# A change to a kernel

A Trainium2 kernel in raw Bass. Each change is traced through the code before it is run; then its result is given, and at the end why.

## The inputs

From the reference program:

~~~python
D_MODEL = 1024
BATCH = 1
SEQ = 512
DEPTH = 2
GRID_W = 64
CTX_LEN = 256
HEAD_DIM = 64
A_HEADS = 8
A_KV_HEADS = 2
A_GROUP = A_HEADS // A_KV_HEADS
A_BLOCK = 128
ROPE_THETA = 10000.0
B_HEADS = 8
NA_ROWS = 8
NA_COLS = 16
C_GROUPS = 4
C_GROUP_W = 128
BRANCH_W = 512
N_BRANCH = 3
D_FF = -(-8 * D_MODEL // (3 * 256)) * 256
IN_SIZES = (A_HEADS * HEAD_DIM, A_KV_HEADS * HEAD_DIM, A_KV_HEADS * HEAD_DIM,
            B_HEADS * HEAD_DIM, B_HEADS * HEAD_DIM, B_HEADS * HEAD_DIM,
            C_GROUPS * C_GROUP_W, N_BRANCH * D_MODEL)
IN_SPLITS = tuple(sum(IN_SIZES[:i + 1]) for i in range(len(IN_SIZES) - 1))
D_IN = sum(IN_SIZES)
DEEPNORM_ALPHA = (2.0 * DEPTH) ** 0.25
DEEPNORM_BETA = (8.0 * DEPTH) ** -0.25
LN_EPS = 1e-6
RMS_EPS = 1e-6
kernel_name = 'hybrid_gqa_natten_fnet_dit_block'
_drawn_inputs = setup_inputs
def setup_inputs(seed: int = 0) -> dict:
    key = jax.random.key(seed)
    ks = jax.random.split(key, 18)
    def nrm(k, shape, s):
        return jax.random.normal(k, shape, jnp.float32) * s
    D = D_MODEL
    return {
        'x': nrm(ks[0], (BATCH, SEQ, D), 1.0),
        'c': nrm(ks[1], (BATCH, D), 1.0),
        'ctx': nrm(ks[2], (BATCH, CTX_LEN, D), 1.0),
        'c_ctx': nrm(ks[3], (D,), 1.0),
        'w_ada': nrm(ks[4], (DEPTH, D, 6 * D), 0.5 * D ** -0.5),
        'b_ada': nrm(ks[5], (DEPTH, 6 * D), 0.02),
        'w_in': nrm(ks[6], (DEPTH, D, D_IN), D ** -0.5),
        'q_norm': 1.0 + nrm(ks[7], (DEPTH, HEAD_DIM), 0.02),
        'k_norm': 1.0 + nrm(ks[8], (DEPTH, HEAD_DIM), 0.02),
        'rpb': nrm(ks[9], (DEPTH, B_HEADS, 2 * NA_ROWS - 1, 2 * NA_COLS - 1), 0.2),
        'w_branch': nrm(ks[10], (DEPTH, N_BRANCH, BRANCH_W, D), BRANCH_W ** -0.5),
        'w_out': nrm(ks[11], (DEPTH, D, D), D ** -0.5 * DEEPNORM_BETA),
        'ln1_g': 1.0 + nrm(ks[12], (DEPTH, D), 0.02),
        'ln1_b': nrm(ks[13], (DEPTH, D), 0.02),
        'w_gu': nrm(ks[14], (DEPTH, D, 2 * D_FF), D ** -0.5),
        'w_down': nrm(ks[15], (DEPTH, D_FF, D), D_FF ** -0.5 * DEEPNORM_BETA),
        'ln2_g': 1.0 + nrm(ks[16], (DEPTH, D), 0.02),
        'ln2_b': nrm(ks[17], (DEPTH, D), 0.02),
    }
def setup_inputs(seed=0):
    import zlib
    import numpy as np
    out = dict(_drawn_inputs(seed))
    spreads = {}
    factors = {'ctx': 7.433,
     'c_ctx': 3.058,
     'b_ada': 5.739,
     'q_norm': 27.648,
     'k_norm': 26.454,
     'rpb': 24.152}
    for name, (base, spread) in spreads.items():
        noise = np.random.default_rng([zlib.crc32(name.encode()), seed]).standard_normal(out[name].shape)
        drawn = base * np.exp(spread * noise) if base else spread * noise
        out[name] = __import__('jax').numpy.asarray(drawn.astype(out[name].dtype))
    for name, factor in factors.items():
        out[name] = (out[name] * factor).astype(out[name].dtype)
    return out
~~~

## The kernel

This version passes the check below. Parts that the changes do not touch are left out, as marked.

~~~python
import concourse.bass as bass
from concourse import mybir
import math
import numpy as np
F32 = mybir.dt.float32
F32R = mybir.dt.float32r
I32 = mybir.dt.int32
ALU = mybir.AluOpType
ACT = mybir.ActivationFunctionType
AX = mybir.AxisListType
DEPTH = 2
D = 1024
LAT, CTX = 512, 256
P = 128
KD = D // P
LT, CT = LAT // P, CTX // P
ALLT = LT + CT
TOK = LAT + CTX
HALF = TOK // 2
HD = 64
# ... lines 21 to 25 left out
D_FF = 2816
FF = D_FF // P
UNIT = 8
HALF_UNIT = UNIT * P // 2
PARTS = ((0, 8), (8, 6), (14, 8))
# ... lines 31 to 42 left out
ADA_UNITS = 6 * D // P
ADA_SLOTS = 3
ORDER = (((0, 1), (3, 2), (4, 5)), ((0, 1), (2, 3), (4, 5)))
FILLS = 8
KEY_COPIES = 2 * 16
FILL_STEPS = 3 * KD
# ... lines 49 to 57 left out
MERGE_B_UNITS = (1, 2, 0, 3, 4, 5, 6, 7, 8, 9)
# ... lines 59 to 69 stand in the diff
FIRST_COLS = 5
FIRST_BY_ACT = (0, 3)
FIRST_STEPS = 12
FIRST_EVACS = KB + KB // 2
# ... lines 74 to 79 stand in the diff
ROPE_STEPS = ROTATE_STEPS + 3 + 2 * ALLT
# ... lines 81 to 83 left out
    def __init__(self, kind, layer, tiles, unit, units, part=None):
        self.kind, self.layer, self.tiles, self.unit, self.units, self.part = kind, layer, tiles, unit, units, part
        self.width = tiles * P
        self.first, self.chunks = 0, 0
        self.groups = ()
        self.at = {}
def plan():
    phases, unit = [], 0
    def add(kind, layer, tiles, units=0, part=None):
# ... lines 93 to 98 left out
    def add_part(name, layer, part, lead=0):
        first, chunks = PARTS[part]
# ... lines 101 to 115 left out
    for layer in range(DEPTH):
# ... lines 117 to 135 left out
    for ph in phases:
        ph.at = dict(counts)
# ... lines 138 to 144 left out
def linear_unit(ph, n):
# ... lines 146 to 151 stand in the diff
    return 3 * g + i if len(ph.groups[0]) < 4 else ph.groups[g][i]
# ... lines 153 to 162 left out
def increments(ph):
# ... lines 164 to 170 left out
        last, n = ends(ph), len(ph.groups)
# ... lines 172 to 201 left out
    if k == "attention":
        pairs = t // 2
        n, turns = HEADS * pairs, len(turn_order(ph))
        return {"part_folded": 2 * HEADS * ph.part, "scored": 2 * n, "max_part": 2 * n, "max_ready": 2 * n, "probs": 2 * n, "inverse": 2 * n, "p_ready": 2 * n,
# ... lines 206 to 211 stand in the diff
    if k == "down":
        return {"summed": KD}
    raise ValueError(k)
def build(nc, x_in, ctx_in, cond, cond_cols, w_first, w_ada, b_ada, stream, qk_gain, norm_rows, bias, ident_in,
          rope_in, dft_ch, dft_lat, dft_ctx, scratch, cond_scratch, out):
    phases, n_units = plan()
    base = (nc.sbuf_base + 63) // 64 * 64
    end = nc.sbuf_top
    cursor = [base]
    def sb(name, shape, dtype=F32, at=None):
        size = (2 if dtype == mybir.dt.bfloat16 else 4) * int(np.prod(shape[1:]))
        if at is None:
            at = cursor[0]
            cursor[0] += (size + 63) // 64 * 64
        assert at + size <= end, (name, at + size - end)
        return nc.alloc_sbuf_tensor_at(name, shape, dtype, offset=at)
    K = 1024
    raw = sb("raw", [P, 2, UNIT * P])
    w_hi = sb("w_hi", [P, 2, UNIT * P], F32R)
    w_lo = sb("w_lo", [P, 2, UNIT * P], F32R)
    h_hi = sb("h_hi", [P, KD, TOK], F32R)
    H_LO = cursor[0]
    h_lo_at = cursor[0]
    h_lo = sb("h_lo", [P, KD, TOK], F32R)
    ACC = cursor[0]
# ... lines 237 to 239 left out
    mods = sb("mods", [P, DEPTH * ADA_UNITS, 2])
    mods_v = mods[:, :, :].rearrange("p (l s k) c -> p l s k c", l=DEPTH, s=6)
    ada_bias = sb("ada_bias", [P, DEPTH * ADA_UNITS])
# ... lines 243 to 258 left out
    R = cursor[0]
# ... lines 260 to 297 left out
    xr = sb("xr", [P, ALLT, D], at=R + 72 * K)
    hid_hi = sb("hid_hi", [P, 8, TOK], F32R, at=R + 24 * K)
# ... lines 300 to 309 stand in the diff
    first_cond = sb("first_cond", [P, 2, D], at=R + 64 * K)
    first_ada = sb("first_ada", [P, 2 * (KD - FIRST_COLS), D], at=ACC)
# ... lines 312 to 314 left out
    ps = nc.alloc_psum_tensor("ps", [P, 8, 512], F32)
    def span(bank, width, start=0):
        n = (start + width + 511) // 512
        return ps[:, bank:bank + n, :].rearrange("p a b -> p (a b)")[:, start:start + width]
    def pair_out(c, part, run):
        first, _, count = run
        return o_sb[:, c, part, QUERY_START * first:QUERY_START * (first + count)]
    def pair_sum(branch, j, run):
        _, first, count = run
# ... lines 324 to 327 left out
    def product(bank, width, rows=slice(0, P)):
        return ps[rows, bank:bank + 2, 0:HALF] if width > LAT else ps[rows, bank, 0:width]
    def halves(cols, width):
        return cols.rearrange("p (a b) -> p a b", b=HALF) if width > LAT else cols
# ... lines 332 to 345 left out
    def S(name):
        if name not in sems:
            sems[name] = nc.alloc_semaphore(name)
        return sems[name]
    raw_ready = [[nc.alloc_semaphore(f"raw_ready{s}{half}") for half in range(2)] for s in range(2)]
# ... lines 351 to 355 left out
    def after(ph, n=1):
        return phases[phases.index(ph) + n]
    PRIMED = ("gated", "branch_read", "merged", "projected", "silu", "hidden", "summed", "added",
              "evacuated", "ada_used")
    def at(ph, name):
        return ph.at.get(name, 0) + (PRIME if name in PRIMED else 0)
    def wait(eng, name, count):
        if count > 0:
            eng.wait_ge(S(name), count)
# ... lines 365 to 370 stand in the diff
    block = nc.Block()
    with block:
        @block.sync
# ... lines 374 to 380 stand in the diff
            def load_ada(kind, first, count):
                for u in range(first, first + count):
                    if u - ADA_SLOTS >= ADA_FIRST:
                        sp.wait_ge(S("ada_used"), PRIME - ADA_FIRST + u - ADA_SLOTS + 1)
# ... lines 385 to 395 left out
            def load_rows(ph, u):
                step = u - ph.unit
                if step == 3:
                    sp.wait_ge(S("merged"), at(ph, "merged"))
                    if at(ph, "shifted"):
# ... lines 401 to 407 stand in the diff
                for g, first in enumerate((4, 10)):
                    i = step - first
                    if 0 <= i < len(ph.groups[g]):
# ... lines 411 to 438 stand in the diff
            def load_first(k):
                sp.dma_start(first_raw[k][:, :, :].rearrange("p a b -> p (a b)"), w_first[k, :, :]).then_inc(first_ready[k], 16)
# ... lines 441 to 446 left out
            for t in range(ALLT):
                src = x_in[t * P:(t + 1) * P, :] if t < LT else ctx_in[(t - LT) * P:(t - LT + 1) * P, :]
# ... lines 449 to 458 left out
            for u in range(n_units):
# ... lines 460 to 466 stand in the diff
                if u >= 2:
# ... lines 468 to 474 stand in the diff
                    nc.gpsimd.tensor_tensor(w_lo[:, u % 2, cols], raw[:, u % 2, cols], w_hi[:, u % 2, cols].bitcast(F32),
                                            ALU.subtract).then_inc(S("lo_made"), 1)
# ... lines 477 to 527 left out
        def _(act):
# ... lines 529 to 537 left out
            def split(u, s):
                for half in range(2):
# ... lines 540 to 545 stand in the diff
                if use:
                    use()
                if not isinstance(u, int) or u + 2 < n_units:
                    split(u + 2, s)
# ... lines 550 to 727 left out
            def piece(ph, what, h, part):
# ... lines 729 to 731 left out
                for x in range(2):
                    rows = slice(HD * x, HD * x + HD)
                    if what == "q":
                        dst, src = q_st[0][h][x][rows, a:b], ps[rows, turn_bank(ph, order), 0:b - a]
                    else:
                        dst, src = k_hh[0][rows, h, a:b], ps[HD * h:HD * h + HD, turn_bank(ph, order), 0:b - a]
                    last = nc.scalar.activation(dst, src, ACT.Copy)
                last.then_inc(S("hi_out"), 1)
            def merge_c(ph):
                nxt = after(ph)
                for n in range(12):
                    c = 2 * (n // 3) + n % 3
                    def use():
                        act.wait_ge(S("merged"), at(ph, "merged") + c - 3)
# ... lines 746 to 753 stand in the diff
            def merge_a(ph):
# ... lines 755 to 895 left out
            def bridge(ph):
# ... lines 897 to 985 left out
                else:
# ... lines 987 to 992 left out
                    applied(ph, 1)
# ... lines 994 to 1000 stand in the diff
                            act.wait_ge(S("hidden"), at(ph, "hidden") + 2 * i + c - 1)
                            nc.scalar.activation(halves(silu_g[:, c, 0:ph.width], ph.width), product(chunk_bank(ph, c), ph.width), ACT.Silu
                                                 ).then_inc(S("silu"), 1)
# ... lines 1004 to 1009 stand in the diff
            for ph in phases:
                {"first_norm": first_norm, "modulate": modulate, "fourier_in": fourier_in, "tokens_a": tokens_a,
# ... lines 1012 to 1014 left out
        def _(dve):
            prime(dve, ("branch_read", "merged", "hidden", "summed", "added", "ada_used"))
# ... lines 1017 to 1023 stand in the diff
                            dve.wait_ge(S("ada_half"), u + 1 - ADA_FIRST)
                        nc.vector.scalar_tensor_tensor(
                            ada_unused[kind][:, :], ada_raw[kind][:, u % ADA_SLOTS, :], 1.0, ada_cond[kind][:, c, :],
                            ALU.mult, ALU.mult, accum_out=mods[:, u:u + 1, c]).then_inc(S(done), 1)
            def ada_three(kind, n):
# ... lines 1029 to 1036 stand in the diff
                count = [start]
                def step(*instructions):
                    for instruction in instructions:
                        count[0] += 1
                        instruction.then_inc(S(name), 1)
                    dve.wait_ge(S(name), count[0])
                return step
# ... lines 1044 to 1145 left out
                    nc.vector.tensor_copy(h_hi[:, k, a:b], turned_columns(ph, k, 0, b - a)).then_inc(S("h_hi"), 1)
# ... lines 1147 to 1205 left out
                        nc.vector.tensor_copy(h_hi[:, k, a:b], some).then_inc(S("h_hi"), 1)
                        dve.wait_ge(S("h_hi"), at(ph, "h_hi") + n)
                        nc.vector.tensor_tensor(h_lo[:, k, a:b], some, h_hi[:, k, a:b].bitcast(F32), ALU.subtract).then_inc(S("h_lo"), 1)
# ... lines 1209 to 1214 left out
            def heads_view(ph, a, t):
# ... lines 1216 to 1227 stand in the diff
                sums = var_s[:, :].rearrange("p (t h) -> p t h", t=ALLT)
                step(nc.vector.memset(var_s[:, :], 1.0))
                dve.wait_ge(S("rope_loaded"), 16 * (ph.layer + 1))
                for n, (g, scale) in enumerate(((0, QSCALE), (1, QSCALE), (2, 1.0), (3, 1.0))):
                    last = nc.vector.scalar_tensor_tensor(
                        rope_g[:, n, :, :], rope[:, n % 2, :, :], scale,
                        gain[:, ph.layer, g, :].unsqueeze(1).broadcast_to([P, ALLT, HD]), ALU.mult, ALU.mult)
                step(last)
# ... lines 1236 to 1241 stand in the diff
                    sq, _ = heads_view(ph, rope_t[t % 2][:, :], t)
# ... lines 1243 to 1248 left out
            def piece(ph, what, h, part):
# ... lines 1250 to 1252 left out
                for x in range(2):
                    rows, other = slice(HD * x, HD * x + HD), slice(HD * (1 - x), HD * (2 - x))
# ... lines 1255 to 1282 left out
                            def of(v, q):
                                return v.rearrange("p h (a q d) -> p h a q d", a=2, q=2)[:, :, :, q, :]
# ... lines 1285 to 1312 left out
            def merge_c(ph):
                w = ph.width
                def pair(chunk, c):
# ... lines 1316 to 1318 left out
                        dve.wait_ge(S("unit_done"), ph.unit + 3 * (c // 2) + 3)
# ... lines 1320 to 1340 stand in the diff
                nc.vector.tensor_tensor(halves(gate, w), halves(gate, w), product(bank, w), ALU.mult).then_inc(S("branch_read"), 1)
# ... lines 1342 to 1516 left out
            def chunk_of_hidden(ph, n, c, count, a, b, bank, wide, gate=silu_g):
                w = b - a
                hi = hid_hi[:, bass.ds(n, 1), a:b].rearrange("p a b -> p (a b)")
                lo = hid_lo[:, bass.ds(n, 1), a:b].rearrange("p a b -> p (a b)")
                up = product(bank, w) if wide else ps[:, bank, 0:w]
                def shaped(x):
                    return halves(x, w) if wide else x
                dve.wait_ge(S("silu"), at(ph, "silu") + count + 1)
                nc.vector.tensor_tensor(up, shaped(gate[:, c % 2, 0:w]), up, ALU.mult).then_inc(S("hidden"), 1)
                dve.wait_ge(S("hidden"), at(ph, "hidden") + count + 1)
                nc.vector.tensor_copy(shaped(hi), up).then_inc(S("hidden_hi"), 1)
                dve.wait_ge(S("hidden_hi"), at(ph, "hidden_hi") + count + 1)
                nc.vector.tensor_tensor(shaped(lo), up, shaped(hi.bitcast(F32)), ALU.subtract).then_inc(S("hidden_lo"), 1)
# ... lines 1530 to 1536 left out
            def bridge(ph):
# ... lines 1538 to 1603 left out
                affine(ph, 1)
# ... lines 1605 to 1611 stand in the diff
                    dve.wait_ge(S("cond_loaded"), 32 + 16 * (len(ADA_WINDOWS) + 1))
# ... lines 1613 to 1643 stand in the diff
                    with dve.Fori(0, KD // DOWN_BANKS) as i:
                        several(i, False)
# ... lines 1646 to 1653 left out
        def _(pe):
# ... lines 1655 to 2102 left out
            def bridge(ph):
# ... lines 2104 to 2110 left out
                        pe.wait_ge(S("hidden_lo"), at(ph, "hidden_lo") - k_tiles + k + 1)
                def late_ready(k):
                    if k >= k_tiles - LATE:
                        pe.wait_ge(S("hidden_lo"), at(ph, "hidden_lo") + k - k_tiles + LATE + 1)
# ... lines 2115 to 2165 left out
                for g, tiles in enumerate(ph.groups):
                    a, b = columns_of(tiles)
                    for c in range(LEAD):
# ... lines 2169 to 2179 left out
                        else:
                            pe.wait_ge(S("silu"), at(ph, "silu") + n)
# ... lines 2182 to 2188 stand in the diff
                        u, bank, wide = ph.unit + 4 * i + 2 * c, chunk_bank(ph, c), ph.width > LAT
                        if c:
                            pe.wait_ge(S("summed"), at(ph, "summed") - 1)
# ... lines 2192 to 2194 left out
                        columns(ph, u, 0, fixed(bank, wide), h_hi, h_lo, KD).then_inc(S("unit_done"), 1)
                        pe.wait_ge(S("summed"), at(ph, "summed") - 2 + 2 * c)
                        pe.wait_ge(S("hidden_lo"), at(ph, "hidden_lo") + 2 * i + c - 1)
# ... lines 2198 to 2203 stand in the diff
                    for s in range(DOWN_BANKS):
                        pe.wait_ge(S("summed"), at(ph, "summed") + DOWN_BANKS * i + s - DOWN_BANKS + 1)
                        columns(ph, ph.unit + DOWN_BANKS * i + s, s % 2, fixed(2 * s, ph.width > LAT), hid_hi, hid_lo, chunks,
                                ready=ready).then_inc(S("unit_done"), 1)
            for ph in phases:
                work = {"first_norm": first_norm, "modulate": modulate, "fourier_in": fourier_in, "tokens_a": tokens_a,
                        "fourier": fourier, "merge_c": merge_c, "merge_a": merge_a, "merge_b": merge_b, "values": values,
                        "attention": attention, "bridge": bridge, "gate_up": gate_up, "down": down}.get(ph.kind)
# ... lines 2212 to 2222 stand in the diff
    return (0, 2)[key] if c == 0 else 6
# ... lines 2224 to 2248 left out
        first, end = max(a, x), min(b, y)
# ... lines 2250 to 2263 left out
    for c, first in ((1, 2 * pairs - 3), (2, 4 * pairs - 3), (3, 4 * pairs)):
        for part in range(pairs - 1):
# ... lines 2266 to 2288 left out
    return sum(len(fill_passes(ph, n)) for n in range(f))
# ... lines 2290 to 2292 left out
    f, part = divmod(n + 2, ph.tiles // 2)
    steps = FILL_STEPS * len(fill_passes(ph, f))
    return f, range(steps * part // (ph.tiles // 2), steps * (part + 1) // (ph.tiles // 2)) if f < FILLS else range(0)
def first_pass_ended(ph, n, late):
    f, part = divmod(n + 2, ph.tiles // 2)
# ... lines 2298 to 2302 left out
    f, rest = divmod(n + 3, pairs)
# ... lines 2304 to 2306 left out
    tiles = [row * GRID_W + block * WIN + col for block in range(GRID_W // WIN)]
    for block in (2, 3):
        half, mirror = P // 2, LAT - tiles[3 - block]
        tiles[block] = np.concatenate([tiles[block][:ROWS], mirror[half + ROWS:], mirror[ROWS:half + ROWS]])
    return np.concatenate(tiles)
def context_order():
    first = np.arange(P)
# ... lines 2314 to 2321 left out
    units = []
# ... lines 2323 to 2346 left out
        gate, up = feature_units(w_gu[l][:, :D_FF]), feature_units(w_gu[l][:, D_FF:])
# ... lines 2348 to 2350 left out
        for n, (first, count) in enumerate(PARTS):
# ... lines 2352 to 2364 left out
    queries, tiles = np.roll(np.arange(LAT), -QUERY_START).reshape(LT, P), np.arange(LAT).reshape(LT, P)
# ... lines 2366 to 2372 left out
        at = 2 * P * t
# ... lines 2374 to 2383 left out
    for half, where in enumerate((pos // GRID_W, pos % GRID_W)):
# ... lines 2385 to 2419 left out
def program(nc, arrays):
    args = [nc.dram_tensor(f"in_{n}", a.shape, mybir.dt.from_np(a.dtype), kind="ExternalInput").ap()
            for n, a in arrays.items()]
    scratch = nc.dram_tensor("scratch", (2 * DEPTH, ALLT, P, D), F32, kind="Internal").ap()
# ... lines 2424 to 2437 left out
~~~

## The check

Each version is built for the chip and then run in the instruction-level simulator with its race detector on. The run must end, and the outputs must be finite and agree with the reference within bounds. A version can fail by a data race, a semaphore race, a deadlock, NaN or inf, wrong values, a read of memory that it has not written, or a refusal by the build. The simulator fills memory that was never written with NaN and refuses most reads of bytes that still belong to an earlier tile. The race detector takes semaphore waits and drains, with what follows from them, as order. Queue order serves between TensorE's matmuls and transposes, except in the row-tile case below; on another engine it does not order a compute instruction's write after an earlier compute instruction's read, whatever the distance. It also counts as data races, when nothing orders them, two engines on one PSUM bank and 32-partition quadrant, reads included; two matmuls from different row tiles of one tiling mode into one bank and quadrant; and two Pool instructions in which different Q7 cores both read or both write the same 16 partitions, the cores being counted from each operand's start partition. A wait on an engine's compute instruction covers its earlier compute instructions. Most reads of SBUF or PSUM bytes last written under another tensor's name are refused, padding included.

## Change 1, to the kernel above

~~~diff
--- before.py
+++ after.py
@@ -59,11 +59,13 @@
 VALUE_BANKS = (4, 5, 6, 7, 2, 3)
 VALUE_ORDER = (2, 3, 4, 5, 0, 1)
 PRIME = 8
-ADA_WINDOWS = {"tokens_a": (16, 32), "merge_c": (32, 48)}
-ADA_LOADS = {"tokens_a": {2: 3, 3: 3, 4: 3, 5: 3, 6: 3, 7: 1}, "merge_c": {3: 3, 7: 2, 8: 3, 9: 2, 10: 3, 11: 3}}
-ADA_AFTER_PAIR = (4, 6, 6, 0)
-ADA_BESIDE = {("gate_up", 0): (48, 4), ("down", 0): (60, 4), ("gate_up", 1): (72, 3), ("down", 1): (81, 4),
-              ("gate_up", 2): (93, 1)}
+ADA_WINDOWS = {("tokens_a", 0): (16, 32), ("merge_c", 0): (32, 48), ("tokens_a", 1): (66, 81), ("merge_c", 1): (81, 96)}
+ADA_LOADS = {("tokens_a", 0): {2: 3, 3: 3, 4: 3, 5: 3, 6: 3, 7: 1}, ("merge_c", 0): {3: 3, 7: 2, 8: 3, 9: 2, 10: 3, 11: 3},
+             ("tokens_a", 1): {2: 3, 3: 3, 4: 3, 5: 3, 6: 3}, ("merge_c", 1): {3: 3, 7: 2, 8: 3, 9: 2, 10: 3, 11: 2}}
+ADA_AFTER_PAIR = ((4, 6, 6, 0), (4, 6, 5, 0))
+ADA_BOTH = 64
+ADA_BESIDE = {("gate_up", 0): (48, 4), ("down", 0): (60, 2)}
+ADA_BESIDE_END = 66
 ADA_PER_PAIR = 6
 ADA_FIRST = 2 * KD
 FIRST_AHEAD = 3
@@ -74,6 +76,12 @@
 GROUPS = {(0, 0): ((0, 1, 2), (3, 4, 5)), (0, 1): ((0, 1, 2, 3), (4, 5)),
           (1, 0): ((0, 1), (2, 3)), (1, 1): ((0, 1), (2, 3))}
 ALL_TILES = (tuple(range(ALLT)),)
+SEVEN = 7
+FACTOR_BANK = (0, 1, 3, 2, 0, 2, 1)
+FACTOR_BEGINS = (True, True, True, True, False, False, False)
+SUMMED_FACTOR = {1: 1, 3: 2, 2: 3, 6: 4}
+CROSSED = {1: 0, 2: 1, 3: 2, 5: 3}
+CROSS_STEPS = 10
 FIRST_ROOT, SECOND_ROOT = 14, 16
 ROOT_BANK = 3
 ROTATE_STEPS = 11 + 3 * ALLT
@@ -146,6 +154,13 @@
     return 2 * KD + 2 * late_chunks(ph) + n
 def last_rows(ph, g):
     return ph.kind == "bridge" and ph.part == 1 and ph.layer == DEPTH - 1 and g == len(ph.groups) - 1
+def sevenfold(ph):
+    return ph.kind == "gate_up" and ph.tiles == ALLT and ph.part > 0
+def factor_slot(ph, j):
+    rest = -SEVEN * ph.chunks % 4
+    return (j + sum(j >= 2 * SEVEN * (x + 1) for x in range(rest))) % 4
+def factor_held(ph, j):
+    return max(x for x in range(j) if factor_slot(ph, x) == factor_slot(ph, j))
 def ada_beside(ph):
     return ADA_BESIDE.get((ph.kind, ph.part)) if ph.layer == 0 and ph.tiles == ALLT and ph.kind in ("gate_up", "down") else None
 def slot_of(ph, g, i):
@@ -206,6 +221,10 @@
                 "turned_p": turns, "hi_out": turns, "lo_out": turns, "attended": n, "moved": n, "folded": n,
                 "o_hi": KB * pairs, "o_lo": KB * pairs, "fill_out": passes_to(ph, FILLS), "k_dup": 3 * ph.part * KEY_COPIES,
                 "fill_lo": passes_to(ph, 6) * ph.part, "fill_half": passes_to(ph, FILLS) - FILLS}
+    if sevenfold(ph):
+        n = ph.chunks
+        return {"silu": n, "hidden": n, "hidden_hi": n, "hidden_lo": n, "factor_done": 5 * n, "factor_hi": 3 * n, "factor_lo": 3 * n,
+                "factor_summed": 4 * n, "first_out": n, "combined": 5 * n}
     if k == "gate_up":
         n = ph.chunks
         return {"silu": n, "hidden": n, "hidden_hi": n, "hidden_lo": n}
@@ -300,10 +319,16 @@
     hid_lo = sb("hid_lo", [P, 8, TOK], F32R, at=R + 48 * K)
     silu_g = sb("silu_g", [P, 2, TOK], at=R)
     silu_late = sb("silu_late", [P, 2, CTX], at=h_lo_at)
-    ada_at = {"tokens_a": ACC, "merge_c": R + 69 * K, "gate_up": R + 72 * K}
-    ada_raw = {k: sb(f"ada_raw_{k}", [P, ADA_SLOTS, D], at=a) for k, a in ada_at.items()}
-    ada_cond = {k: sb(f"ada_cond_{k}", [P, 2, D], at=a + 12 * K) for k, a in ada_at.items()}
-    ada_unused = {k: sb(f"ada_unused_{k}", [P, D], mybir.dt.bfloat16, at=a + 20 * K) for k, a in ada_at.items()}
+    ada_at = {"tokens_a": (ACC, ACC + 12 * K, ACC + 20 * K), "merge_c": (R + 69 * K, R + 81 * K, R + 89 * K),
+              "gate_up": (R + 6 * K, R + 96 * K, R + 18 * K)}
+    ada_raw = {k: sb(f"ada_raw_{k}", [P, ADA_SLOTS, D], at=a) for k, (a, _, _) in ada_at.items()}
+    ada_cond = {k: sb(f"ada_cond_{k}", [P, 2, D], at=a) for k, (_, a, _) in ada_at.items()}
+    ada_unused = {k: sb(f"ada_unused_{k}", [P, D], mybir.dt.bfloat16, at=a) for k, (_, _, a) in ada_at.items()}
+    crossed_hi = [sb(f"crossed_hi{x}", [P, KD // 2, HALF], F32R, at=R + (6, 12, 18, 96)[x] * K) for x in range(4)]
+    crossed_lo = [sb(f"crossed_lo{x}", [P, KD // 2, HALF], F32R, at=R + (72 + 6 * x) * K) for x in range(4)]
+    crossed = [sb(f"crossed{x}", [P, KD // 2, HALF], at=R + (72 + 6 * x) * K) for x in range(4)]
+    factor_sum = sb("factor_sum", [P, HALF_UNIT], at=R + 102 * K)
+    silu_seven, pair_u2, pair_p1 = silu_g[:, 0:1, :], silu_g[:, 1, 0:HALF], silu_g[:, 1, HALF:TOK]
     first_at = (R, R + 8 * K, R + 16 * K, R + 48 * K, R + 56 * K)
     first_raw = [sb(f"first_raw{k}", [P, KD, 2 * P], at=a) for k, a in enumerate(first_at)]
     first_rows = sb("first_rows", [2, FIRST_COLS, 2 * P], at=H_LO + 6 * 4 * TOK)
@@ -365,6 +390,34 @@
     def prime(eng, names):
         for name in names:
             eng.sem_inc(S(name), PRIME)
+    def factor_of(ph, j):
+        n, i = divmod(j, SEVEN)
+        slots = raw[:, 0, 0:HALF_UNIT], raw[:, 0, HALF_UNIT:], raw[:, 1, 0:HALF_UNIT], raw[:, 1, HALF_UNIT:]
+        return (slots[0], factor_sum[:, :], slots[0], slots[2], slots[1], slots[3], factor_sum[:, :])[i]
+    def half_slot(w, q):
+        return w[:, q // 2, HALF_UNIT * (q % 2):HALF_UNIT * (q % 2 + 1)]
+    def factor_count(ph, j, names, before, early):
+        n, i = divmod(j, SEVEN)
+        few, many = names
+        if early:
+            return (few, at(ph, few) + 3 * n + i + 1) if i < 3 else (many, before + 4 * n + i - 2)
+        if i in (3, 6):
+            return many, before + 2 * n + i // 3
+        return few, at(ph, few) + 5 * n + (i + 1 if i < 3 else i)
+    def factor_done(ph, j):
+        return factor_count(ph, j, ("factor_done", "unit_done"), ph.unit, False)
+    def factor_hi(ph, j):
+        return factor_count(ph, j, ("factor_hi", "hi_made"), 2 * ph.unit, True)
+    def factor_lo(ph, j):
+        return factor_count(ph, j, ("factor_lo", "lo_made"), 2 * ph.unit, True)
+    def wait_for(eng, name_and_count):
+        name, count = name_and_count
+        eng.wait_ge(S(name), count)
+    def seven_of(u):
+        for ph in phases:
+            if sevenfold(ph) and ph.unit <= u < ph.unit + ph.units:
+                return ph
+        return None
     TERMS = ("lo_hi", "hi_lo", "hi_hi")
     def term(name, slot, x_hi, x_lo):
         return {"lo_hi": (w_lo, x_hi), "hi_lo": (w_hi, x_lo), "hi_hi": (w_hi, x_hi)}[name]
@@ -374,7 +427,13 @@
         def _(sp):
             def load_unit(u):
                 for half in range(2):
-                    if u >= 2:
+                    held = seven_of(u - 2)
+                    if held:
+                        n, up = divmod(u - 2 - held.unit, 2)
+                        wait_for(sp, factor_lo(held, SEVEN * n + ((2, 4), (3, 5))[up][half]))
+                        if not up:
+                            sp.wait_ge(S("factor_summed"), at(held, "factor_summed") + 4 * n + 4)
+                    elif u >= 2:
                         sp.wait_ge(S("lo_made"), 2 * (u - 2) + half + 1)
                     sp.dma_start(raw[:, u % 2, HALF_UNIT * half:HALF_UNIT * (half + 1)],
                                  stream[u, :, HALF_UNIT * half:HALF_UNIT * (half + 1)]).then_inc(raw_ready[u % 2][half], 16)
@@ -401,7 +460,7 @@
                         sp.wait_ge(S("shifted"), at(ph, "shifted"))
                         sp.wait_ge(S("stored"), at(ph, "stored"))
                     if ph.layer == 0 and ph.part == 1:
-                        sp.wait_ge(S("ada_used"), PRIME - ADA_FIRST + DEPTH * ADA_UNITS)
+                        sp.wait_ge(S("ada_used"), PRIME - ADA_FIRST + ADA_BESIDE_END)
                     for n in range(2):
                         sp.dma_start(ln_rows[:, n, :], norm_rows[ph.layer, ph.part, n, :].partition_broadcast(P)
                                      ).then_inc(S("rows_loaded"), 16)
@@ -411,28 +470,30 @@
                         t = ph.groups[g][i]
                         sp.dma_start(xr[:, t, :], rows_of(ph, t)).then_inc(S(f"x_loaded{g}"), 16)
             def window(ph, u):
-                loads = ADA_LOADS[ph.kind]
+                loads = ADA_LOADS[ph.kind, ph.layer]
                 step = u - ph.unit
                 if step not in loads:
                     return
                 if step == min(loads):
                     if ph.kind == "tokens_a":
                         sp.wait_ge(S("first_mods"), KD)
+                        if ph.layer:
+                            sp.wait_ge(S("rows_turned"), at(ph, "rows_turned"))
                     else:
                         sp.wait_ge(S("mixed"), at(ph, "mixed"))
                     load_cond(ph.kind)
-                n = ADA_WINDOWS[ph.kind][0] + sum(count for other, count in loads.items() if other < step)
+                n = ADA_WINDOWS[ph.kind, ph.layer][0] + sum(count for other, count in loads.items() if other < step)
                 load_ada(ph.kind, n, loads[step])
             def beside(ph, u):
                 first, count = ada_beside(ph)
-                each = 4 if ph.kind == "gate_up" and ph.part else 2
-                n, rest = divmod(u - ph.unit - 2, each)
+                n, rest = divmod(u - ph.unit - 2, 2)
                 if rest or n not in range(count):
                     return
                 if first == ADA_UNITS and n == 0:
                     sp.wait_ge(S("normed"), at(ph, "normed"))
                     sp.wait_ge(S("normed_odd"), at(ph, "normed_odd"))
                     sp.wait_ge(S("stored"), at(ph, "stored"))
+                    sp.wait_ge(S("turned"), at(ph, "turned"))
                     load_cond("gate_up")
                 load_ada("gate_up", first + ADA_SLOTS * n, ADA_SLOTS)
             sp.dma_start(cond_act[:, :, :], cond_cols[:, :, :]).then_inc(S("cond_loaded"), 16)
@@ -460,7 +521,7 @@
                 for ph in phases:
                     if ph.kind == "bridge":
                         load_rows(ph, u)
-                    elif ph.kind in ADA_WINDOWS and ph.layer == 0:
+                    elif (ph.kind, ph.layer) in ADA_WINDOWS:
                         window(ph, u)
                     elif ada_beside(ph):
                         beside(ph, u)
@@ -468,7 +529,18 @@
                     load_unit(u)
         @block.gpsimd
         def _(pool):
+            def factor_lows(ph, n):
+                for j in range(SEVEN * n, SEVEN * n + SEVEN):
+                    slot, src = factor_slot(ph, j), factor_of(ph, j)
+                    wait_for(pool, factor_hi(ph, j))
+                    nc.gpsimd.tensor_tensor(half_slot(w_lo, slot), src, half_slot(w_hi, slot).bitcast(F32),
+                                            ALU.subtract).then_inc(S(factor_lo(ph, j)[0]), 1)
             def lo_part(u):
+                seven = seven_of(u)
+                if seven:
+                    if (u - seven.unit) % 2 == 0:
+                        factor_lows(seven, (u - seven.unit) // 2)
+                    return
                 for half in range(2):
                     cols = slice(HALF_UNIT * half, HALF_UNIT * (half + 1))
                     pool.wait_ge(S("hi_made"), 2 * u + half + 1)
@@ -540,6 +612,18 @@
                     cols = slice(HALF_UNIT * half, HALF_UNIT * (half + 1))
                     act.wait_ge(raw_ready[s][half], 8 * (u - s) + 16)
                     nc.scalar.activation(w_hi[:, s, cols], raw[:, s, cols], ACT.Copy).then_inc(S("hi_made"), 1)
+            def factor_split(ph, j):
+                n, i = divmod(j, SEVEN)
+                slot, u = factor_slot(ph, j), ph.unit + 2 * n
+                if i in SUMMED_FACTOR:
+                    act.wait_ge(S("factor_summed"), at(ph, "factor_summed") + 4 * n + SUMMED_FACTOR[i])
+                elif i == 0:
+                    act.wait_ge(raw_ready[0][0], 8 * u + 16)
+                elif i == 4:
+                    act.wait_ge(raw_ready[0][1], 8 * u + 16)
+                else:
+                    act.wait_ge(raw_ready[1][1], 8 * u + 16)
+                nc.scalar.activation(half_slot(w_hi, slot), factor_of(ph, j), ACT.Copy).then_inc(S(factor_hi(ph, j)[0]), 1)
             warmed = [0]
             def unit_done(u, s, use=None):
                 act.wait_ge(S("unit_done"), u + 1)
@@ -746,8 +830,7 @@
                         nc.scalar.activation(halves(gate_c[:, c % 4, 0:ph.width], ph.width), product(2 * (c % 2), ph.width), ACT.Sigmoid
                                              ).then_inc(S("gated"), 1)
                     if n == 11:
-                        if not ph.layer:
-                            act.wait_ge(S("ada_used"), PRIME - ADA_FIRST + ADA_WINDOWS[ph.kind][1])
+                        act.wait_ge(S("ada_used"), PRIME - ADA_FIRST + ADA_WINDOWS[ph.kind, ph.layer][1])
                         for name in start_pieces(nxt):
                             piece(nxt, *name)
                     unit_done(ph.unit + n, n % 2, use if n % 3 < 2 else None)
@@ -994,7 +1077,38 @@
                     store(ph, 1)
                 if ends(ph):
                     act.wait_ge(S("stored"), at(ph, "stored") + 16 * (ph.tiles + 1))
+            def seven_products(ph):
+                last = SEVEN * ph.chunks
+                for j in range(last):
+                    n, i = divmod(j, SEVEN)
+                    bank = seven_bank(n)
+                    wait_for(act, factor_done(ph, j))
+                    if i == 0:
+                        if n:
+                            act.wait_ge(S("combined"), at(ph, "combined") + 5 * n - 2)
+                        nc.scalar.activation(pair_p1, ps[:, bank, 0:HALF], ACT.Copy).then_inc(S("first_out"), 1)
+                    if j + 4 < last:
+                        wait_for(act, factor_done(ph, factor_held(ph, j + 4)))
+                        factor_split(ph, j + 4)
+                    else:
+                        slot, half = divmod(j + 4 - last, 2)
+                        act.wait_ge(raw_ready[slot][half], 8 * (ph.unit + ph.units) + 16)
+                        nc.scalar.activation(half_slot(w_hi, 2 * slot + half), half_slot(raw, 2 * slot + half), ACT.Copy).then_inc(S("hi_made"), 1)
+                    if i == 6:
+                        act.wait_ge(S("combined"), at(ph, "combined") + 5 * n + 5)
+                        act.wait_ge(S("hidden"), at(ph, "hidden") + n)
+                        nc.scalar.activation(halves(silu_seven[:, 0, :], TOK), product(bank, TOK), ACT.Silu).then_inc(S("silu"), 1)
+            def crossed_his(ph):
+                act.wait_ge(S("crossed"), CROSS_STEPS)
+                act.wait_ge(S("ada_used"), PRIME - ADA_FIRST + ADA_BESIDE_END)
+                for x in range(4):
+                    nc.scalar.activation(crossed_hi[x][:, :, :], crossed[x][:, :, :], ACT.Copy).then_inc(S("crossed_hi"), 1)
             def gate_up(ph):
+                if sevenfold(ph):
+                    seven_products(ph)
+                    return
+                if sevenfold(after(ph, -1)):
+                    act.wait_ge(S("hidden"), at(ph, "hidden"))
                 with act.Fori(0, ph.chunks // 2) as i:
                     for c in range(2):
                         def use():
@@ -1004,6 +1118,18 @@
                         unit_done(ph.unit + 4 * i + 2 * c, 0, use)
                         unit_done(ph.unit + 4 * i + 2 * c + 1, 1)
             def down(ph):
+                nxt = after(ph)
+                if sevenfold(nxt):
+                    for n in range(KD):
+                        if n < KD - 2:
+                            unit_done(ph.unit + n, n % 2)
+                        else:
+                            act.wait_ge(S("unit_done"), ph.unit + n + 1)
+                            for j in range(2):
+                                factor_split(nxt, 2 * (n - KD + 2) + j)
+                        if n == KD - 4 and ph.part == 0:
+                            crossed_his(ph)
+                    return
                 with act.Fori(0, KD // 2) as i:
                     for s in range(2):
                         unit_done(ph.unit + 2 * i + s, s)
@@ -1017,7 +1143,7 @@
             def ada_units(kind, first, end):
                 for u in range(first, end):
                     dve.wait_ge(ada_ready[u % ADA_SLOTS], 16 * ((u - ADA_FIRST) // ADA_SLOTS) + 16)
-                    for c, done in enumerate(("ada_half", "ada_used")):
+                    for c, done in enumerate(("ada_half", "ada_used")) if u < ADA_BOTH else ((0, "ada_used"),):
                         if c == 0:
                             dve.wait_ge(S("ada_used"), PRIME + u - ADA_FIRST)
                         else:
@@ -1029,8 +1155,9 @@
                 ada_units(kind, ADA_SLOTS * n, ADA_SLOTS * n + ADA_SLOTS)
             def ada_biased(first, end, count):
                 dve.wait_ge(S("ada_used"), PRIME - ADA_FIRST + end)
-                nc.vector.tensor_tensor(mods[:, first:end, :], mods[:, first:end, :],
-                                        ada_bias[:, first:end].unsqueeze(2).broadcast_to([P, end - first, 2]), ALU.add
+                n = 2 if first < ADA_BOTH else 1
+                nc.vector.tensor_tensor(mods[:, first:end, 0:n], mods[:, first:end, 0:n],
+                                        ada_bias[:, first:end].unsqueeze(2).broadcast_to([P, end - first, n]), ALU.add
                                         ).then_inc(S("mods_ready"), 1)
                 dve.wait_ge(S("mods_ready"), count)
             def chain(name, start):
@@ -1216,12 +1343,12 @@
                 n = NH_A if t < ph.tiles else KV_A
                 return a[:, (NH_A - n) * HD:].rearrange("p (h d) -> p h d", d=HD), n
             def tokens_a(ph):
+                first, end = ADA_WINDOWS[ph.kind, ph.layer]
                 if ph.layer:
                     parts_of_h(after(ph, -1), 1)
                     dve.wait_ge(S("stored"), at(ph, "stored"))
                 else:
                     dve.wait_ge(S("cond_loaded"), 16 * 3)
-                    first, end = ADA_WINDOWS[ph.kind]
                     ada_units(ph.kind, first, first + 4)
                     dve.wait_ge(S("gain_loaded"), 16)
                 step = chain("rope_step", at(ph, "rope_step"))
@@ -1236,6 +1363,9 @@
                 if not ph.layer:
                     ada_units(ph.kind, first + 4, end)
                     ada_biased(first, end, 1)
+                else:
+                    dve.wait_ge(S("cond_loaded"), 16 * 6)
+                    ada_units(ph.kind, first, end)
                 dve.wait_ge(S("evacuated"), at(ph, "evacuated") + ph.tiles + ALLT)
                 for t in range(ALLT):
                     x, n = heads_view(ph, tok_a[:, t, :], t)
@@ -1320,21 +1450,22 @@
                     dve.wait_ge(S("gated"), at(ph, "gated") + c + 1)
                     nc.vector.tensor_tensor(halves(chunk, w), halves(gate_c[:, c % 4, 0:w], w), product(4 + 2 * (c % 2), w), ALU.mult
                                             ).then_inc(S("merged"), 1)
-                if not ph.layer:
-                    dve.wait_ge(S("cond_loaded"), 16 * 4)
-                    n, end = ADA_WINDOWS[ph.kind]
+                dve.wait_ge(S("cond_loaded"), 16 * (7 if ph.layer else 4))
+                n, end = ADA_WINDOWS[ph.kind, ph.layer]
                 for c in range(KD):
                     if c == KD - 2:
                         for name in start_pieces(after(ph)):
                             piece(after(ph), *name)
                     pair(acc[:, c, 0:w], c)
-                    if c % 2 and not ph.layer:
-                        ada_units(ph.kind, n, n + ADA_AFTER_PAIR[c // 2])
-                        n += ADA_AFTER_PAIR[c // 2]
+                    if c % 2:
+                        ada_units(ph.kind, n, n + ADA_AFTER_PAIR[ph.layer][c // 2])
+                        n += ADA_AFTER_PAIR[ph.layer][c // 2]
                     if c == 1 and ROTATED_FIRST[ph.layer] < ALLT:
                         rotate(ph, ROTATED_FIRST[ph.layer], ALLT)
-                if not ph.layer:
-                    ada_biased(ADA_WINDOWS[ph.kind][0], end, 2)
+                if ph.layer:
+                    ada_biased(ADA_BOTH, end, MODS_READY[1, 1])
+                else:
+                    ada_biased(ADA_WINDOWS[ph.kind, 0][0], end, MODS_READY[0, 1])
             def gate_chunk(ph, c, gate, bank):
                 w = ph.width
                 dve.wait_ge(S("gated"), at(ph, "gated") + c + 1)
@@ -1605,7 +1736,64 @@
                 if not ends(ph):
                     roots(ph, 1, 1)
                     applied(ph, 1)
+            def first_sums_of(ph, n):
+                u, made = ph.unit + 2 * n, at(ph, "factor_summed") + 4 * n
+                g0, u0, u1 = factor_of(ph, 0), factor_of(ph, 3), factor_of(ph, 5)
+                dve.wait_ge(raw_ready[1][0], 8 * u + 16)
+                dve.wait_ge(raw_ready[1][1], 8 * u + 16)
+                if n:
+                    wait_for(dve, factor_lo(ph, SEVEN * n - 1))
+                nc.vector.tensor_tensor(factor_sum[:, :], u0, u1, ALU.add).then_inc(S("factor_summed"), 1)
+                dve.wait_ge(raw_ready[0][0], 8 * u + 16)
+                nc.vector.tensor_tensor(u0, g0, u0, ALU.subtract).then_inc(S("factor_summed"), 1)
+                wait_for(dve, factor_lo(ph, SEVEN * n))
+                dve.wait_ge(S("factor_summed"), made + 2)
+                nc.vector.tensor_tensor(g0, u1, u0, ALU.subtract).then_inc(S("factor_summed"), 1)
+            def last_sum_of(ph, n):
+                u, made = ph.unit + 2 * n, at(ph, "factor_summed") + 4 * n
+                dve.wait_ge(raw_ready[0][1], 8 * u + 16)
+                wait_for(dve, factor_lo(ph, SEVEN * n + 1))
+                dve.wait_ge(S("factor_summed"), made + 3)
+                nc.vector.tensor_tensor(factor_sum[:, :], factor_of(ph, 4), factor_of(ph, 2), ALU.subtract).then_inc(S("factor_summed"), 1)
+            def seven_products(ph):
+                for n in range(ph.chunks):
+                    a, c, d, b = (ps[:, seven_bank(n) + x, 0:HALF] for x in range(4))
+                    made = at(ph, "combined") + 5 * n
+                    last_sum_of(ph, n)
+                    dve.wait_ge(S("first_out"), at(ph, "first_out") + n + 1)
+                    wait_for(dve, factor_done(ph, SEVEN * n + 2))
+                    nc.vector.tensor_tensor(pair_u2, b, pair_p1, ALU.add).then_inc(S("combined"), 1)
+                    wait_for(dve, factor_done(ph, SEVEN * n + 3))
+                    dve.wait_ge(S("combined"), made + 1)
+                    nc.vector.tensor_tensor(pair_p1, d, pair_u2, ALU.add).then_inc(S("combined"), 1)
+                    dve.wait_ge(S("combined"), made + 2)
+                    nc.vector.tensor_tensor(b, c, pair_p1, ALU.add).then_inc(S("combined"), 1)
+                    if n + 1 < ph.chunks:
+                        first_sums_of(ph, n + 1)
+                    wait_for(dve, factor_done(ph, SEVEN * n + 5))
+                    nc.vector.tensor_tensor(d, d, pair_u2, ALU.add).then_inc(S("combined"), 1)
+                    wait_for(dve, factor_done(ph, SEVEN * n + 6))
+                    nc.vector.tensor_tensor(c, c, pair_u2, ALU.add).then_inc(S("combined"), 1)
+                    chunk_of_hidden(ph, n, 0, n, 0, TOK, seven_bank(n) + 2, True, silu_seven)
+            def crossing(ph):
+                step = chain("crossed", 0)
+                hi, lo = ({(r, t): x[:, 4 * r:4 * r + 4, HALF * t:HALF * t + HALF].bitcast(F32) for r in range(2) for t in range(2)}
+                          for x in (h_hi, h_lo))
+                t1, t2, t3, t4 = (x[:, :, :] for x in crossed)
+                def of(dst, a, b, op):
+                    return lambda: step(nc.vector.tensor_tensor(dst, a, b, op))
+                return [of(t1, hi[0, 1], hi[0, 0], ALU.subtract), of(t4, lo[0, 1], lo[0, 0], ALU.subtract), of(t1, t1, t4, ALU.add),
+                        of(t2, hi[1, 1], t1, ALU.subtract), of(t2, t2, lo[1, 1], ALU.add),
+                        of(t3, hi[1, 1], hi[0, 1], ALU.subtract), of(t4, lo[1, 1], lo[0, 1], ALU.subtract), of(t3, t3, t4, ALU.add),
+                        of(t4, hi[1, 0], t2, ALU.subtract), of(t4, t4, lo[1, 0], ALU.add)]
+            def crossed_rest(x):
+                dve.wait_ge(S("crossed_hi"), x + 1)
+                nc.vector.tensor_tensor(crossed_lo[x][:, :, :], crossed[x][:, :, :], crossed_hi[x][:, :, :].bitcast(F32),
+                                        ALU.subtract).then_inc(S("crossed_lo"), 1)
             def gate_up(ph):
+                if sevenfold(ph):
+                    seven_products(ph)
+                    return
                 w = ph.width
                 beside = ada_beside(ph)
                 if beside and beside[0] == ADA_UNITS:
@@ -1613,31 +1801,44 @@
                 def pair(i, ada):
                     for c in range(2):
                         n = 2 * i + c
-                        if ada and not ph.part:
+                        if ada:
                             ada_three("gate_up", beside[0] // ADA_SLOTS + n)
-                        elif ada and c:
-                            ada_three("gate_up", beside[0] // ADA_SLOTS + i)
                         dve.wait_ge(S("unit_done"), ph.unit + 4 * i + 2 * c + 2)
                         chunk_of_hidden(ph, ph.first + n, c, n, 0, w, chunk_bank(ph, c) + 2, w > LAT)
-                loaded = beside[1] // (1 if ph.part else 2) if beside else 0
+                loaded = beside[1] // 2 if beside else 0
                 for i in range(loaded):
                     pair(i, True)
-                if (ph.kind, ph.part) == list(ADA_BESIDE)[-1] and beside:
-                    ada_biased(ADA_UNITS, DEPTH * ADA_UNITS, MODS_READY[1, 0])
                 if loaded < ph.chunks // 2:
                     with dve.Fori(loaded, ph.chunks // 2) as i:
                         pair(i, False)
             def down(ph):
                 beside, w = ada_beside(ph), ph.width
-                def several(i, ada):
+                def several(i, unrolled):
                     for s in range(DOWN_BANKS):
                         n = DOWN_BANKS * i + s
-                        if s % 2 and ada:
+                        if unrolled and s % 2 and beside and n // 2 < beside[1]:
                             ada_three("gate_up", (beside[0] + ADA_SLOTS * (n // 2)) // ADA_SLOTS)
                         dve.wait_ge(S("unit_done"), ph.unit + n + 1)
                         summed(ph, n, [(acc[:, bass.ds(n, 1), a:b].rearrange("p a b -> p (a b)"), stretch(2 * s, a, b, w),
                                         mods_v[:, ph.layer, 5, bass.ds(n, 1), c]) for a, b, c in stretches(w)])
-                if beside:
+                        if unrolled:
+                            beside_down(n)
+                nxt = after(ph)
+                steps = []
+                if sevenfold(nxt) and ph.part == 0:
+                    dve.wait_ge(S("stored"), at(ph, "stored"))
+                    dve.wait_ge(S("normed"), at(ph, "normed"))
+                    steps = crossing(ph)
+                def beside_down(n):
+                    for step in steps[2 * n:2 * n + 2]:
+                        step()
+                    if n == KD - 3 and steps:
+                        ada_biased(ADA_UNITS, ADA_BOTH, MODS_READY[1, 0])
+                        for x in range(4):
+                            crossed_rest(x)
+                    if n == KD - 2:
+                        first_sums_of(nxt, 0)
+                if sevenfold(nxt):
                     for i in range(KD // DOWN_BANKS):
                         several(i, True)
                 else:
@@ -2182,7 +2383,40 @@
                         group_columns(u + 1, 1, lead_bank(g, 2 * c + 1), h_hi, h_lo, KD, a, b,
                                       between=turn_columns(ph, 1) if g == 0 and c == LEAD - 1 else lambda k: None
                                       ).then_inc(S("unit_done"), 1)
+            def seven_products(ph):
+                for j in range(SEVEN * ph.chunks):
+                    n, i = divmod(j, SEVEN)
+                    bank = seven_bank(n) + FACTOR_BANK[i]
+                    if i == 0:
+                        if n < 2:
+                            pe.wait_ge(S("summed"), at(ph, "summed") - 2 + 2 * n)
+                        else:
+                            pe.wait_ge(S("silu"), at(ph, "silu") + n - 1)
+                    elif i == 2 and n > 1:
+                        pe.wait_ge(S("hidden_lo"), at(ph, "hidden_lo") + n - 1)
+                    elif i == 4:
+                        pe.wait_ge(S("first_out"), at(ph, "first_out") + n + 1)
+                    elif i > 4:
+                        pe.wait_ge(S("combined"), at(ph, "combined") + 5 * n + i - 3)
+                    if i in CROSSED:
+                        x_hi, x_lo, first, a = crossed_hi[CROSSED[i]], crossed_lo[CROSSED[i]], 0, 0
+                        if n == 0 and ph.part == 1:
+                            pe.wait_ge(S("crossed_lo"), CROSSED[i] + 1)
+                    else:
+                        x_hi, x_lo, first, a = h_hi, h_lo, KD // 2 * (i > 0), HALF * (i == 6)
+                    wait_for(pe, factor_lo(ph, j))
+                    slot = factor_slot(ph, j)
+                    for k in range(KD // 2):
+                        for name in TERMS:
+                            w, x = term(name, 0, x_hi, x_lo)
+                            last = nc.tensor.matmul(ps[:, bank, 0:HALF], half_slot(w, slot)[:, k * P:(k + 1) * P], x[:, first + k, a:a + HALF],
+                                                    start=FACTOR_BEGINS[i] and k == 0 and name == TERMS[0],
+                                                    stop=k == KD // 2 - 1 and name == TERMS[-1], skip_group_check=True)
+                    last.then_inc(S(factor_done(ph, j)[0]), 1)
             def gate_up(ph):
+                if sevenfold(ph):
+                    seven_products(ph)
+                    return
                 pe.wait_ge(S("summed"), at(ph, "summed") - DOWN_BANKS + 1)
                 with pe.Fori(0, ph.chunks // 2) as i:
                     for c in range(2):
@@ -2198,6 +2432,8 @@
                         columns(ph, u + 1, 1, fixed(bank + 2, wide), h_hi, h_lo, KD).then_inc(S("unit_done"), 1)
             def down(ph):
                 chunks = PARTS[ph.part][1]
+                if sevenfold(after(ph, -1)):
+                    pe.wait_ge(S("hidden_lo"), at(ph, "hidden_lo") - 1)
                 def ready(k):
                     pe.wait_ge(S("hidden_lo"), at(ph, "hidden_lo") - chunks + k + 1)
                 with pe.Fori(0, KD // DOWN_BANKS) as i:
@@ -2212,11 +2448,13 @@
                 if work:
                     work(ph)
 TOKEN_BANKS = ((6, 7, 0, 1, 2, 3, 4, 5), (1, 2, 0, 3, 4, 5, 6, 7))
-MODS_READY = {(0, 1): 2, (1, 0): 3, (1, 1): 3}
+MODS_READY = {(0, 1): 2, (1, 0): 3, (1, 1): 4}
 def token_banks(ph):
     return [TOKEN_BANKS[ph.layer][n % 8] for n in range(ph.tiles + ALLT)]
 def chunk_bank(ph, c):
     return 4 * ((c + (ph.part == 0)) % 2)
+def seven_bank(n):
+    return 4 * (n % 2)
 def lead_bank(g, n):
     return (2 * KD + 2 * LEAD * g + n) % PRODUCT_BANKS
 def qk_bank(c, key):
~~~

### Trace

1. The diff, hunk by hunk.
- Constants: ada windows keyed by kind and layer, `ADA_BOTH`, `ADA_BESIDE_END` 66.
- Tables for seven products: `FACTOR_BANK`, `FACTOR_BEGINS`, `SUMMED_FACTOR`, `CROSSED`.
- `sevenfold`, `factor_slot`, `factor_held`; new counts in `increments`.
- SBUF: `crossed_hi`, `crossed_lo`, `crossed`, `factor_sum`, and the moved ada buffers.
- `factor_of` and the `factor_count` family.
- Sync: `load_unit` waits on `factor_lo` and `factor_summed`; window and beside loads change.
- Pool: `factor_lows`.
- ACT: `factor_split`, `seven_products`, `crossed_his`, `down`.
- DVE: ada on one column after unit 64, `first_sums_of`, `last_sum_of`, `seven_products`, `crossing`, `crossed_rest`.
- PE: `seven_products` on banks `4*(n%2)` to `+3`; `down` gains one wait. `MODS_READY[1,1]` becomes 4.

2. Is the algebra right? Let the halves be g0, g1, u0, u1 and the blocks x[r,t]. The sums are S1=u0+u1, S3=g0-u0, S2=u1-S3, S4=g1-S2. `crossing` gives T1=x01-x00, T2=x11-T1, T3=x11-x01, T4=x10-T2. Bank 0 holds g0·x00, then adds g1·x10, which is gate t0. Bank 3 holds S2·T2, bank 2 S3·T3, bank 1 S1·T1. `pair_u2`=P6+P1 and `pair_p1`=P7+U2. Bank 3 becomes P5+U3, which is up t1. Bank 2 gains u1·T4 then U2, giving up t0. Bank 1 gains S4·x11 then U2, giving gate t1. These are the seven-product formulas. Each vector add has one PSUM input at most, with fp32 output.

3. PSUM accumulation. Factors 0 to 3 start banks 0, 1, 3, 2; factors 4, 5, 6 continue banks 0, 2, 1. The Trainium skill's PSUM page says a start clears the bits of the whole bank. No second start falls in those banks before the continuations, and DVE only reads banks 1 and 2 until then. Factor 4 waits for `first_out`, factor 5 for `combined` 5n+2, factor 6 for 5n+3, so PE never meets a reader there. For n=2, factor 0 waits for silu n-1=1 and factor 2 for hidden_lo 1, which free banks 0 to 3.

4. Do the counts match? For n=0, early counts are factor_hi 1,2,3 then hi_made 2·unit+1..4. `factor_done` takes 1,2,3,4,5 for i=0,1,2,4,5, and `unit_done` takes 1,2 for i=3,6. Totals are 3, 4, 5, 2 per chunk, the 3 and the 5 as in `increments`. For n=5 of six chunks, factor 6 gives hi_made 2·unit+24 = 2·(unit+12). Closed.

5. Weight slots with six chunks: rest = -42 mod 4 = 2. j=13 is slot 1, j=14 slot 3, j=28 slot (30 mod 4)=2, j=38..41 are slots 0..3. At j=10 ACT splits 14, held by 11, and waits for factor 11, which PE can finish since its split came at j=7. At j=11 it waits for 12, at j=12 for 13; those need `combined` 5n+2 and 5n+3, which DVE gives from factors 9 and 10. With four chunks rest=0. The last four splits fill slots 0..3 for the next units. No cycle.

6. Loader cycle? The next gate halves wait for factor_lo of i=2 and i=4 and for factor_summed 4n+4; the up halves wait for i=3 and i=5. The S4 sum is made at the start of the chunk, the splits of i=3..5 follow PE by four, and DVE reaches `first_sums_of(n+1)` after `combined` 3. It needs factor_lo(7n+6), split at j=7n+2. All can proceed.

7. Same-engine order within DVE's pair combinations. `pair_p1` is rewritten after `combined` made+1, bank 3 after made+2; bank 1, read by the third add, is written by the fifth after factor 6, which PE issued only after `combined` 5n+3. `pair_u2` in the next chunk is rewritten after the silu wait, and ACT's silu waited for 5n+5. Every write after a read is closed by a wait. The `crossing` chain also waits after each step.

8. The same test on `first_sums_of`. The first instruction is `tensor_tensor(factor_sum[:, :], u0, u1, ALU.add)`, reading u0 = `raw[:, 1, 0:512]`. Next come `dve.wait_ge(raw_ready[0][0], 8 * u + 16)` and `tensor_tensor(u0, g0, u0, ALU.subtract)`, writing those same bytes. Is the earlier read ordered before this write? The first instruction raises `factor_summed` to made+1, but nothing waits for made+1 before the second instruction; the wait for made+2 stands only before the third. The one wait between them is for the DMA of the gate half. For n=0 that load waits on `lo_made`; for n=1 it waits on factor_lo(2) and factor_summed 4 of chunk 0. Neither follows from the read in question, so it gives no transitive cover. Queue order on DVE does not order a write after an earlier read in this check. The pair is open in every chunk, first at n=0 from `beside_down(KD-2)`.

9. The other sums there: S2 over g0 waits for factor_lo(7n) and made+2, so ACT, Pool and the second sum have read g0. S4 over `factor_sum` waits for factor_lo(7n+1) and made+3. The first sum waits for factor_lo(7n-1). These close, which leaves only the u0 overwrite.

10. Build side: `factor_sum` ends at R+104 KiB. The left-out allocations fix R, so the total cannot be formed here. Operands are same-partition fp32 and F32R with matching quadrants. The moved ada waits end at unit 66 before `crossed_hi` is written over `ada_raw` at R+6K, and `crossed_his` waits for that.

11. Weighing: algebra, counts, slots and PSUM order hold. The unordered overwrite of u0 after the S1 read exists on every schedule and needs no unlucky timing for the detector. The remaining doubt is the unseen space total. The forecast is a data race on `raw`'s up half between two vector instructions.

Verdict before the run: it fails with a data race (chance of passing: 14 in 100).

### Result

The version deadlocked.

~~~text
DeadlockException: Deadlock detected!
simulate(): machine quiescent with 54 timeline(s) still parked — deadlock:
  core 0 I-18445: parked on SemWait { wait: SyncWait { sync_type: semaphore, id: 128, ant_name: Some("lo_made"), wait_mode: sem_ge_reg, wait_value: None, wait_reg: Some("PE_tmp_18442") }, receive_overhead_ns: 29 }
  co
~~~

## Trying a fix

The cut message shows PE parked at a register-valued wait on `lo_made`; the other parked entries are lost. `ADA_WINDOWS` grew from two keys to four, but DVE's layer-0 `gate_up` still waits for `32 + 16 * (len(ADA_WINDOWS) + 1)`: 112 instead of 80. Counts 96 and 112 belong to layer 1's windows, as its own waits for `16 * 6` and `16 * 7` show. DVE stops before unit 48; `load_ada` for 51 stops SP on `ada_used`, before `load_unit(ph.unit + 4)`. ACT cannot split that unit, so PE likely parks in its loop's second turn. The repair must ask for the fifth increment; the window table itself is wanted. Step 8's overwrite, not yet reached, gets a wait for `made + 1` as well.

~~~diff
--- before.py
+++ after.py
@@ -1746,4 +1746,5 @@
                 nc.vector.tensor_tensor(factor_sum[:, :], u0, u1, ALU.add).then_inc(S("factor_summed"), 1)
                 dve.wait_ge(raw_ready[0][0], 8 * u + 16)
+                dve.wait_ge(S("factor_summed"), made + 1)
                 nc.vector.tensor_tensor(u0, g0, u0, ALU.subtract).then_inc(S("factor_summed"), 1)
                 wait_for(dve, factor_lo(ph, SEVEN * n))
@@ -1798,5 +1799,5 @@
                 beside = ada_beside(ph)
                 if beside and beside[0] == ADA_UNITS:
-                    dve.wait_ge(S("cond_loaded"), 32 + 16 * (len(ADA_WINDOWS) + 1))
+                    dve.wait_ge(S("cond_loaded"), 16 * 5)
                 def pair(i, ada):
                     for c in range(2):
~~~

The count 80 is reached by the two early loads, the layer-0 windows and the `gate_up` load, so DVE consumes unit 48 and SP goes on. The wait for `made + 1` is raised by the sum just before it, so it closes the overwrite without a cycle. Everything after `gate_up` is still unrun: the moved buffers at `R + 6 * K`, layer 1's windows at `ACC`, and the one-column modulation could hide another fault. A pass is more likely than not. Chance of passing: 66 in 100.

The patched version passed the check.

The pass confirms that the count of 80 cures the deadlock; the patched version was not run on a chip. The wait for `made + 1` rests on the check's rule that queue order on DVE does not order a write after an earlier read. The second early load and the body of `load_cond` stand in left-out lines, so the increments that they add are inferred from the printed waits.

## Why change 1 failed

The deciding rule comes from the code: a wait needs a count that can be reached by work which the wait does not itself hold back. Before change 1 both entries of `ADA_WINDOWS` belonged to layer 0, whose windows precede this `gate_up`, so the length of the table matched the loads already issued.

A chip would be expected to hang as well, because the missing increments are issued only after work that this wait holds back. The debugging page of the Trainium skill names unsatisfiable semaphore waits as a cause of hangs. That was not run.

The trace in hindsight. No step visited the wait on `cond_loaded` in `gate_up`. It is printed between two hunks, and its text did not change while its value did. Step 1 listed `ADA_WINDOWS` only as rekeyed and never counted its uses. Step 6 concluded that "All can proceed" after testing only the stream loader inside the seven products. Setting `len(ADA_WINDOWS)` = 4 beside layer 1's waits `16 * 6` and `16 * 7` would have shown the fault.

Step 8 rightly found no printed wait for made+1 between the read of u0 and its overwrite. Step 11 was too sure that the detector would report it. The first run stopped earlier than the `down` where that pair first runs, and the patched version had the wait in place, so the runs do not bear that forecast out.

Step 10 tested new addresses but not the counts of the waits on `cond_loaded`. Step 11 was therefore wrong that the counts hold and that the only remaining doubt was the unseen space total: the counts of step 4 were those of the seven products alone.

To carry over. When a change adds entries to a table, search for every use of it, `len()` included, and recompute any semaphore threshold built from it against the increments that can arrive while that wait still holds.
